# Transformer encoder block with two attention branches and top-4 mixture-of-experts

A Trainium2 kernel in raw Bass, and a series of changes to it. Each change is traced through the code, then its result is given.

The kernel runs the attention part first, then routes 512 rows to 32 experts and processes one (expert, pass) item per loop trip (four on Pool), with at most `CAP` = 96 rows each. Pool gathers an item's rows through a column of `idx` and later adds `ysb` back into `acc` through the same column. PE builds row indices with one-hot matmuls into `idx_ps` (bank 7), and does the expert matmuls on operands that ACT and DVE split into a high and a low part. DVE turns `idx_ps` into `f6` and then a column of `idx`, makes the gates and finishes the activation, while ACT scales the result into `ysb`. All ordering between engines comes from counting semaphores such as `idx_done`, `idx_ready`, `hid_ready`, `hidT_lo`, `gathered` and `scattered`.

## The inputs

The reference program's inputs, by name, type and shape:

~~~text
x: float32 [1, 512, 1024]
g_mix: float32 [1, 1024]
w_in: float32 [1, 1024, 3584]
qa_norm: float32 [1, 64]
ka_norm: float32 [1, 64]
sink_b: float32 [1, 8]
w_branch_a: float32 [1, 512, 1024]
w_branch_b: float32 [1, 512, 1024]
w_out: float32 [1, 1024, 1024]
g_ffn: float32 [1, 1024]
w_router: float32 [1, 1024, 32]
b_router: float32 [1, 32]
w_gate_up: float32 [1, 32, 1024, 2048]
b_gate_up: float32 [1, 32, 2048]
w_down: float32 [1, 32, 1024, 1024]
b_down: float32 [1, 32, 1024]
g_final: float32 [1024]
~~~

## The kernel

This version passes the check below. Parts that the changes do not touch are left out, as marked.

~~~python
import numpy as np
import concourse.bass as bass
from concourse import mybir
from contextlib import ExitStack
SEQ, D, HD = 512, 1024, 64
NT, KD = SEQ // 128, D // 128
E, FF, TOPK = 32, 1024, 4
CAP = 96
PASSES = -(-SEQ // CAP)
EPS = 1e-6
SLOT = 2048
NRAW = 8
NSPLIT = 6
NIN, NIN_SPLIT = 4, 3
NCH = 12
def encoder_block(nc, x, g_mix, w_in, qa_norm, ka_norm, sink_b, w_branch_a, w_branch_b, w_out, g_ffn, w_router,
                  b_router, w_gate_up, b_gate_up, w_down, b_down, g_final, rope, h2buf, acc, bias_parts, out):
    F32, BF16, I32, F32R = mybir.dt.float32, mybir.dt.bfloat16, mybir.dt.int32, mybir.dt.float32r
    ALU, ACT, AX = mybir.AluOpType, mybir.ActivationFunctionType, mybir.AxisListType
    NEG = -1e30
    ROWS = SEQ + CAP
    JOBS = 16
    SCALE = HD ** -0.5
    ctx = ExitStack()
    with ctx:
        def sb(name, shape, dt=F32):
            return ctx.enter_context(nc.sbuf_tensor(name, shape, dt))
        def sem(name):
            return ctx.enter_context(nc.semaphore(name))
        ARENA = (nc.sbuf_usable_end - 196 * 1024) // 32 * 32
        def at(name, kib, shape, dt=F32):
            return nc.alloc_sbuf_tensor_at(name, shape, dt, offset=ARENA + int(kib * 1024))
# ... lines 33 to 59 left out
        WO_RAW, WO_HI = (16, 24, 188, 32), (80, 88, 112, 40)
# ... lines 61 to 75 left out
        XT = at("XT", 178, [128, 2, KD, CAP], F32R)
# ... lines 77 to 94 left out
        idle_neg = sb("idle_neg", [128, 1])
        feats = sb("feats", [128, NT, E, 6], BF16)
        shared = sb("shared", [128, 512])
        rp = shared[:, :].rearrange("p (c t n) -> p c t n", t=4, n=32)
        posx = shared[:, 0:128].rearrange("p (c e) -> p c e", e=E)
        ex = shared[:, 128:256].rearrange("p (c e) -> p c e", e=E)
        onehot = shared[:, 256:448].bitcast(BF16).rearrange("p (c n) -> p c n", n=CAP)
        gains = sb("gains", [128, 2, HD])
        sink = sb("sink", [128, 8])
# ... lines 104 to 114 left out
        rinv = sb("rinv", [128, 4])
        lg = sb("lg", [128, NT, E])
        m8 = sb("m8", [128, 8])
        m8x = sb("m8x", [128, 8])
        repl = sb("repl", [128, E])
        mask = sb("mask", [128, NT, E], BF16)
        negl = sb("negl", [128, NT])
        gsum = sb("gsum", [128, NT])
        cmax = sb("cmax", [128, 1])
        over = sb("over", [128, 8])
        npass = sb("npass", [128, 1])
        items_i = sb("items_i", [128, 2], I32)
        tgt = sb("tgt", [128, NT])
        sel = sb("sel", [96, CAP], BF16)
        f6 = sb("f6", [CAP, 6])
        s1 = sb("s1", [CAP, 1])
        s2 = sb("s2", [CAP, 1])
        idx = sb("idx", [CAP, 4], I32)
        gate_c = sb("gate_c", [CAP, 1])
        assert nc.sbuf_base <= ARENA
        ps = ctx.enter_context(nc.psum_tensor("ps", [128, 8, 512], F32))
        idx_ps = ps[0:CAP, 7, 448:454]
        ADDED = 3 * 16
        x_in = [sem(f"x_in{c}") for c in range(NT)]
        g_mix_in = sem("g_mix_in")
        consts_in = sem("consts_in")
        late_in = sem("late_in")
        chunk_in = [sem(f"chunk_in{s}") for s in range(NIN)]
        wo_in = [sem(f"wo_in{s}") for s in range(4)]
        expert_in = [sem(f"expert_in{s}") for s in range(NCH)]
        in_hi = sem("in_hi")
        in_lo = sem("in_lo")
        in_used = sem("in_used")
        branches_used = sem("branches_used")
        ex_hi = sem("ex_hi")
        ex_lo = sem("ex_lo")
        ex_used = sem("ex_used")
        pool_step = sem("pool_step")
        eps_set = sem("eps_set")
        ident_set = sem("ident_set")
        pool_past = sem("pool_past")
        zero_set = sem("zero_set")
        pool_consts = sem("pool_consts")
        part_mod_set = sem("part_mod_set")
        gcol_ps = sem("gcol_ps")
        gcol_ready = sem("gcol_ready")
        sq_done = sem("sq_done")
        rt_done = sem("rt_done")
        dve_step = sem("dve_step")
        xn_ready = sem("xn_ready")
        hT_ps = sem("hT_ps")
        hT_hi = sem("hT_hi")
        hT_lo = sem("hT_lo")
        proj_ps = sem("proj_ps")
        proj_out = sem("proj_out")
        hs_ready = sem("hs_ready")
        hrt_done = sem("hrt_done")
        rope_done = sem("rope_done")
        qT_ps = sem("qT_ps")
        qT_a = sem("qT_a")
        qT_d = sem("qT_d")
        scores_ps = sem("scores_ps")
        negm_ready = sem("negm_ready")
# ... lines 178 to 195 left out
        wout_ps = sem("wout_ps")
        x1_ready = sem("x1_ready")
        sq2_done = sem("sq2_done")
        rt2_done = sem("rt2_done")
        xn2_ready = sem("xn2_ready")
        rows_stored = sem("rows_stored")
        h2T_ps = sem("h2T_ps")
        h2T_a = sem("h2T_a")
        h2T_d = sem("h2T_d")
        logits_ps = sem("logits_ps")
        lg_ready = sem("lg_ready")
        ex_done = sem("ex_done")
        mask_ready = sem("mask_ready")
        pos_ps = sem("pos_ps")
        route_ready = sem("route_ready")
        items_ready = sem("items_ready")
        bias_in = sem("bias_in")
        bias_ready = sem("bias_ready")
        bias_back = sem("bias_back")
        onehot_ready = sem("onehot_ready")
        idx_done = sem("idx_done")
        idx_ready = sem("idx_ready")
        gathered = sem("gathered")
        scattered = sem("scattered")
        xt_ps = sem("xt_ps")
        xt_hi = sem("xt_hi")
        xt_lo = sem("xt_lo")
        sel_ready = sem("sel_ready")
        gate_ready = sem("gate_ready")
        pair_ps = sem("pair_ps")
        clamp_ready = sem("clamp_ready")
        sig_done = sem("sig_done")
        hid_ready = sem("hid_ready")
        hidT_ps = sem("hidT_ps")
        hidT_hi = sem("hidT_hi")
        hidT_lo = sem("hidT_lo")
        down_begun = sem("down_begun")
        y_ready = sem("y_ready")
# ... lines 234 to 239 left out
        def kp(ap):
            return ap.rearrange("(k p) n -> p k n", p=128)
        IN_CHUNKS, CHUNKS = 14, 18
        chunk_src = [kp(w_in[0, s * 512:(s + 1) * 512, g * 512:(g + 1) * 512]) for g in range(7) for s in range(2)]
        chunk_src += [kp(w[0, :, h * 512:(h + 1) * 512]) for h in range(2) for w in (w_branch_a, w_branch_b)]
        def blocks(t, width):
            return t.rearrange("p (k n) -> p k n", n=width)
        def expert_src(e, s):
            if s < 8:
                half, k2 = s // 4, s % 4
                w = w_gate_up[0, e, k2 * 256:(k2 + 1) * 256, :].rearrange("(p k) (t n) -> p (k t) n", k=2, t=2)
                return w[:, :, half * 512:(half + 1) * 512]
            return w_down[0, e, (s - 8) * 256:(s - 7) * 256, :].rearrange("(p k) n -> p (k n)", k=2)
        def raw_slot(i, s):
            n = (i * NCH + s + NRAW - 2) % NRAW
            return raw[:, n, :] if isinstance(n, int) else raw[:, bass.ds(n, 1), :].rearrange("p one n -> p (one n)")
        def load_expert(sp, i, s, e):
            dst = raw_slot(i, s)
            if s < 8:
                dst = dst.rearrange("p (a n) -> p a n", a=4)
            sp.dma_start(dst, expert_src(e, s)).then_inc(expert_in[s], 16)
        def expert_w(s, part, k, t):
            return split[:, s % NSPLIT, part, (2 * k + t) * 512:(2 * k + t + 1) * 512]
        def window(n):
            return [kb for kb in (n - 1, n, n + 1) if 0 <= kb < NT]
        WW = 384
        block = ctx.enter_context(nc.Block())
        @block.sync
        def _(sp):
# ... lines 269 to 276 left out
            def load_wo(j):
                sp.dma_start(blocks(wo[j][:, :], D), kp(w_out[0, j * 256:(j + 1) * 256, :])).then_inc(wo_in[j], 16)
# ... lines 279 to 291 left out
            sp.wait_ge(wout_ps, 2 * NT)
            sp.wait_ge(scattered, ADDED)
            sp.dma_start(bias_tab[0:96, :], bias_parts).then_inc(bias_back, 16)
            for s in range(4, NRAW):
# ... lines 296 to 301 left out
            with sp.Fori(1, items) as i:
                for s in range(NCH):
                    sp.wait_ge(ex_lo, i * NCH + s - NRAW + 1)
                    load_expert(sp, i, s, i % E)
            sp.wait_ge(scattered, items * 16 + ADDED)
            acc_v = acc[0:SEQ, :].rearrange("(c p) n -> c p n", p=128)
            out_v = out.rearrange("b (c p) n -> (b c) p n", p=128)
# ... lines 309 to 315 left out
        def _(pool):
# ... lines 317 to 329 left out
            g.memset(part_mod[:, :], 999.0)
            g.memset(feats[:, :, :, 2:3], 1.0).then_inc(pool_step, 1)
            pool.wait_ge(pool_step, 2)
            g.affine_select(out=identb[:, :], in_=identb[:, :], compare_op=ALU.not_equal, fill=1.0, base=0,
# ... lines 334 to 347 left out
            g.iota(idle_neg[:, :], pattern=[[0, 1]], base=-SEQ, channel_multiplier=-1,
                   allow_small_or_imprecise_dtypes=True)
            g.iota(feats[:, :, :, 0:1], pattern=[[0, NT], [0, E], [0, 1]], base=0, channel_multiplier=1,
                   allow_small_or_imprecise_dtypes=True)
            g.iota(feats[:, :, :, 1:2], pattern=[[128, NT], [0, E], [0, 1]], base=0, channel_multiplier=0,
                   allow_small_or_imprecise_dtypes=True).then_inc(pool_consts, 1)
            pool.wait_ge(pool_consts, 1)
# ... lines 355 to 358 left out
            pool.wait_ge(zero_set, 1)
            pool.dma_start(h2buf[SEQ:ROWS, :], zeros[:, :]).then_inc(scattered, 16)
            pool.dma_start(acc[SEQ:ROWS, :], zeros[:, :]).then_inc(scattered, 16)
            for q in range(3):
                rows = slice(32 * q, 32 * q + 32)
                pool.dma_start(bias32[rows, 0:2 * FF], b_gate_up[0]).then_inc(bias_in, 16)
                pool.dma_start(bias32[rows, 2 * FF:3 * FF], b_down[0]).then_inc(bias_in, 16)
            pool.wait_ge(bias_in, 96)
            chain = [2]
            def link(ins):
                chain[0] += 1
                ins.then_inc(pool_step, 1)
                pool.wait_ge(pool_step, chain[0])
            part1, part2 = slice(32, 64), slice(64, 96)
            link(g.tensor_copy(bias_new[0:96, :], bias32[0:96, :]))
            for rows in (part1, part2):
# ... lines 375 to 378 left out
            pool.wait_ge(bias_ready, 1)
            pool.dma_start(bias_parts, bias_new[0:96, :]).then_inc(scattered, 16)
            pool.wait_ge(rows_stored, 2 * NT * 16)
            pool.wait_ge(scattered, ADDED)
            def gather(col):
                g.indirect_dma_start(out=xg, out_offset=None, in_=h2buf,
                                     in_offset=bass.IndirectOffsetOnAxis(ap=idx[:, col:col + 1], axis=0)
                                     ).then_inc(gathered, 16)
            pool.wait_ge(idx_ready, 1)
            gather(0)
            pool.wait_ge(items_ready, 1)
            items = pool.value_load(items_i[0:1, 0:1], min_val=E, max_val=E * PASSES)
            with pool.Fori(0, items, 4) as i4:
                for u in range(4):
                    pool.wait_ge(idx_ready, i4 + u + 2)
                    pool.wait_ge(xt_ps, i4 + u + 1)
                    pool.sem_inc(pool_past, 1)
                    gather((u + 1) % 4)
                    pool.wait_ge(scattered, 16 * (i4 + u) + ADDED)
                    pool.wait_ge(y_ready, 2 * (i4 + u) + 3)
                    pool.sem_inc(pool_past, 1)
                    g.indirect_dma_start(out=acc, out_offset=bass.IndirectOffsetOnAxis(ap=idx[:, u:u + 1], axis=0),
                                         in_=ysb, in_offset=None, compute_op=ALU.add).then_inc(scattered, 16)
        @block.scalar
        def _(act):
# ... lines 404 to 418 left out
            def in_split_hi(n):
                if n >= IN_CHUNKS:
                    return
                act.wait_ge(chunk_in[n % NIN], 16 * (n // NIN + 1))
                if n >= NIN_SPLIT:
                    act.wait_ge(in_used, n - NIN_SPLIT + 1)
                a.activation(split[:, n % NIN_SPLIT, 0, :], raw[:, n % NIN, :], ACT.Copy).then_inc(in_hi, 1)
# ... lines 426 to 454 left out
            for grp in range(7):
                if grp == 3:
                    act.wait_ge(scattered, ADDED)
                if grp:
                    in_split_hi(2 * grp + 2)
# ... lines 460 to 477 left out
            def exps(j):
                w = SEQ if j < 8 else WW
                act.wait_ge(negm_ready, j + 1)
                if j >= 2:
                    act.wait_ge(pT_ps, 4 * (j - 1))
                for n in range(4):
                    a.activation(probs[:, j % 2, n, 0:w], ps[:, n, 0:w], ACT.Exp, bias=negm[:, j % 2, n:n + 1],
                                 scale=SCALE, accum_out=psum_p[:, j % 2, n:n + 1]).then_inc(exps_done, 1)
                if j >= 8:
                    a.activation(esink[:, j % 2, :], negm[:, j % 2, :], ACT.Exp,
                                 bias=sink[:, j - 8:j - 7]).then_inc(esink_done, 1)
            def branch_hi(n):
                m = n % NIN
                act.wait_ge(chunk_in[m], 16 * (n // NIN + 1))
                a.activation(br_hi[:, m, :], raw[:, m, :], ACT.Copy).then_inc(br_hi_done, 1)
            def oT_b_hi(p):
                act.wait_ge(oT_out, 5 + p)
                a.activation(oTb_hi[:, p, :], oTb[:, p, :], ACT.Copy).then_inc(oT_hi, 1)
# ... lines 496 to 514 left out
            def wo_split_hi(j):
                act.wait_ge(wo_in[j], 16)
                a.activation(wo_hi[j][:, :], wo[j][:, :], ACT.Copy).then_inc(wo_hi_done, 1)
# ... lines 518 to 525 left out
            def h2T_half(c):
                act.wait_ge(h2T_ps, c + 1)
                if c >= 2:
                    act.wait_ge(logits_ps, c - 1)
                a.activation(h2T[:, c % 2, 0:4, :], ps[:, 0, :].rearrange("p (k n) -> p k n", n=128),
                             ACT.Copy).then_inc(h2T_a, 1)
            def ex_split_hi(i, s):
                act.wait_ge(expert_in[s], (i + 1) * 16)
                act.wait_ge(ex_used, i * NCH + s + 1)
                a.activation(split[:, s % NSPLIT, 0, :], raw_slot(i, s), ACT.Copy).then_inc(ex_hi, 1)
            act_v = acc[0:SEQ, :].rearrange("(c p) n -> c p n", p=128)
            h2_v = h2buf[0:SEQ, :].rearrange("(c p) n -> c p n", p=128)
            def root(c):
                act.wait_ge(x1_ready, 2 * c + 2)
                act.dma_start(act_v[c], xs[:, c, :]).then_inc(rows_stored, 16)
                a.activation(xn2[c], xs[:, c, :], ACT.Square, accum_out=ss[:, c:c + 1]).then_inc(sq2_done, 1)
                act.wait_ge(sq2_done, c + 1)
                a.activation(ss[:, c:c + 1], ss[:, c:c + 1], ACT.Sqrt, bias=eps[:, 0:1],
                             scale=1.0 / D).then_inc(rt2_done, 1)
            def store_rows(c):
                act.wait_ge(xn2_ready, c + 1)
                act.dma_start(h2_v[c], xn2[c]).then_inc(rows_stored, 16)
            def top_exp(c):
                act.wait_ge(lg_ready, c + 1)
                a.activation(ex[:, c, :], lg[:, c, :], ACT.Exp, bias=negl[:, c:c + 1]).then_inc(ex_done, 1)
# ... lines 551 to 575 left out
            def rows_hi(n):
                act.wait_ge(xt_ps, n)
                for t in range(2):
                    last = a.activation(XT[:, 0, 4 * t:4 * t + 4, :],
                                        ps[:, t, 0:4 * CAP].rearrange("p (k n) -> p k n", n=CAP), ACT.Copy)
                last.then_inc(xt_hi, 1)
            def hidden_hi(half, n):
                act.wait_ge(hidT_ps, n)
                a.activation(hidT[:, 0, 4 * half:4 * half + 4, :],
                             ps[:, 6 + half, 0:4 * CAP].rearrange("p (k n) -> p k n", n=CAP),
                             ACT.Copy).then_inc(hidT_hi, 1)
# ... lines 587 to 590 left out
            def act_item(i, nxt):
# ... lines 592 to 611 left out
                act.wait_ge(ex_used, (i + 1) * NCH + NSPLIT)
                act.wait_ge(gate_ready, i + 1)
                act.wait_ge(scattered, 16 * i + ADDED)
                for t in range(2):
                    a.activation(ysb[:, t * 512:(t + 1) * 512], ps[0:CAP, 4 + t, :], ACT.Copy,
                                 scale=gate_c[:, 0:1]).then_inc(y_ready, 1)
            with act.Fori(0, last_item) as i:
                act_item(i, True)
# ... lines 620 to 629 left out
        def _(dve):
            v = nc.vector
            steps = [0]
            def link(ins):
                steps[0] += 1
                ins.then_inc(dve_step, 1)
                dve.wait_ge(dve_step, steps[0])
            for c in range(NT):
                dve.wait_ge(rt_done, c + 1)
# ... lines 639 to 644 left out
            def in_split_lo(n):
                if n >= IN_CHUNKS:
                    return
                dve.wait_ge(in_hi, n + 1)
                v.tensor_tensor(split[:, n % NIN_SPLIT, 1, :], raw[:, n % NIN, :],
                                split[:, n % NIN_SPLIT, 0, :].bitcast(F32), ALU.subtract).then_inc(in_lo, 1)
# ... lines 651 to 661 left out
            for c in range(NT):
# ... lines 663 to 667 left out
                link(v.tensor_tensor(rt1, qk[:, c, 0:768], qk[:, c, 0:768], ALU.mult))
                v.tensor_reduce(hs[:, c, :], rt1.rearrange("p (h n) -> p h n", n=HD), AX.X,
                                ALU.add).then_inc(hs_ready, 1)
                dve.wait_ge(hrt_done, c + 1)
                link(v.reciprocal(hs[:, c, :], hs[:, c, :]))
# ... lines 673 to 678 left out
                for br in range(2):
# ... lines 680 to 689 left out
                    v.tensor_tensor(x1, x1, t2, ALU.subtract)
                    last = v.tensor_tensor(x2, x2, t1, ALU.add)
                last.then_inc(rope_done, 1)
                in_split_lo(2 * c + 9)
# ... lines 694 to 698 left out
            def row_max(j):
                w = SEQ if j < 8 else WW
                dve.wait_ge(scores_ps, j + 1)
                if j:
                    dve.wait_ge(negm_ready, j)
                link(v.reduce_max(mx[:, :], ps[:, 0:4, 0:w], AX.X))
                if j < 8:
                    v.tensor_scalar(negm[:, j % 2, :], mx[:, :], -SCALE, None, ALU.mult).then_inc(negm_ready, 1)
                else:
                    link(v.tensor_scalar(mx[:, :], mx[:, :], SCALE, sink[:, j - 8:j - 7], ALU.mult, ALU.max))
                    v.tensor_scalar(negm[:, j % 2, :], mx[:, :], -1.0, None, ALU.mult).then_inc(negm_ready, 1)
            def diagonals(j):
                dve.wait_ge(exps_done, 4 * j + 4)
                total = psum_p[:, j % 2, :]
                if j >= 8:
                    dve.wait_ge(esink_done, j - 7)
                    link(v.tensor_tensor(total, total, esink[:, j % 2, :], ALU.add))
                if j:
                    dve.wait_ge(diag_ready, j)
# ... lines 718 to 723 left out
            def branch_lo(n):
                m = n % NIN
                dve.wait_ge(br_hi_done, n - IN_CHUNKS + 1)
                v.tensor_tensor(br_lo[:, m, :], raw[:, m, :], br_hi[:, m, :].bitcast(F32),
                                ALU.subtract).then_inc(br_lo_done, 1)
            def oT_b_lo(p):
                dve.wait_ge(oT_hi, 2 + p)
                v.tensor_tensor(oTb_lo[:, p, :], oTb[:, p, :], oTb_hi[:, p, :].bitcast(F32),
                                ALU.subtract).then_inc(oT_lo, 1)
# ... lines 733 to 758 left out
            def merge_lo(c):
                dve.wait_ge(mT_hi_done, c + 1)
                v.tensor_tensor(mT_lo[:, c, :], mT[:, c, :], mT_hi[:, c, :].bitcast(F32),
                                ALU.subtract).then_inc(mT_lo_done, 1)
            def wo_split_lo(j):
                dve.wait_ge(wo_hi_done, j + 1)
                v.tensor_tensor(wo_lo[j][:, :], wo[j][:, :], wo_hi[j][:, :].bitcast(F32),
                                ALU.subtract).then_inc(wo_lo_done, 1)
            for c in range(KD):
# ... lines 768 to 772 left out
                link(v.tensor_tensor(mtmp[:, c % 2, :], gT[:, 8 + c, :], ps[:, b + 1, :], ALU.mult))
                v.tensor_tensor(mT[:, c, :], mT[:, c, :], mtmp[:, c % 2, :], ALU.add).then_inc(merged, 1)
                merge_lo(c)
                if c in (4, 5):
# ... lines 777 to 779 left out
            def residual(n):
                c, t = n // 2, n % 2
                dve.wait_ge(wout_ps, n + 1)
                half = xs[:, c, t * 512:(t + 1) * 512]
                v.tensor_tensor(half, half, ps[:, 4 + n % 4, :], ALU.add).then_inc(x1_ready, 1)
            def norm(c):
                dve.wait_ge(rt2_done, c + 1)
                if c == 0:
                    dve.wait_ge(late_in, 32)
                link(v.reciprocal(rstd[:, c:c + 1], ss[:, c:c + 1]))
                v.scalar_tensor_tensor(out=xn2[c], in0=xs[:, c, :], scalar=rstd[:, c:c + 1], in1=gffn[:, :],
                                       op0=ALU.mult, op1=ALU.mult).then_inc(xn2_ready, 1)
            def h2_out(c):
                dve.wait_ge(h2T_ps, c + 1)
                if c >= 2:
                    dve.wait_ge(logits_ps, c - 1)
                v.tensor_copy(h2T[:, c % 2, 4:8, :],
                              ps[:, 1, :].rearrange("p (k n) -> p k n", n=128)).then_inc(h2T_d, 1)
            def choose(c):
                dve.wait_ge(logits_ps, c + 1)
                link(v.tensor_tensor(lg[:, c, :], ps[:, 2 + c % 2, c * E:(c + 1) * E], brt[:, :], ALU.add))
                if c:
                    dve.wait_ge(mask_ready, c)
# ... lines 803 to 808 left out
            def softmax(c0, c1):
                dve.wait_ge(ex_done, c1)
                dve.wait_ge(mask_ready, c1)
                exs, total = ex[:, c0:c1, :], gsum[:, c0:c1]
                link(v.tensor_tensor(exs, exs, mask[:, c0:c1, :], ALU.mult))
                link(v.tensor_reduce(total, exs, AX.X, ALU.add))
                link(v.reciprocal(total, total))
                link(v.tensor_tensor(exs, exs, total.unsqueeze(2).to_broadcast([128, c1 - c0, E]), ALU.mult))
                for part in range(3, 6):
                    link(v.tensor_copy(feats[:, c0:c1, :, part], exs))
                    if part < 5:
                        link(v.tensor_tensor(exs, exs, feats[:, c0:c1, :, part], ALU.subtract))
            def ex_split_lo(i, s):
                dve.wait_ge(ex_hi, i * NCH + s + 1)
                v.tensor_tensor(split[:, s % NSPLIT, 1, :], raw_slot(i, s), split[:, s % NSPLIT, 0, :].bitcast(F32),
                                ALU.subtract).then_inc(ex_lo, 1)
# ... lines 825 to 846 left out
            link(v.scalar_tensor_tensor(out=posx[:, :, :], in0=ps[:, 4, 0:128].rearrange("p (c e) -> p c e", e=E),
                                        scalar=1024.0, in1=mask[:, :, :], op0=ALU.add, op1=ALU.mult))
            v.tensor_scalar(posx[:, :, :], posx[:, :, :], -1024.0, None, ALU.add).then_inc(route_ready, 1)
            softmax(3, 4)
            dve.wait_ge(route_ready, 1)
            first = steps[0]
            def serve(i, n_link):
                e, b = i % E, i // E
                v.tensor_scalar(tgt[:, :], posx[:, :, bass.ds(e, 1)].rearrange("p c one -> p (c one)"),
                                passoff[:, bass.ds(b, 1)], None, ALU.subtract).then_inc(dve_step, 1)
                dve.wait_ge(dve_step, n_link)
                v.tensor_tensor(onehot, iota_cap[:, :].unsqueeze(1).to_broadcast([128, NT, CAP]),
                                tgt[:, :].unsqueeze(2).to_broadcast([128, NT, CAP]),
                                ALU.is_equal).then_inc(onehot_ready, 1)
            def index(n, n_link, col):
                dve.wait_ge(idx_done, n)
                v.tensor_copy(f6[:, :], idx_ps).then_inc(dve_step, 1)
                dve.wait_ge(dve_step, n_link)
                v.tensor_reduce(s1[:, :], f6[:, 0:2], AX.X, ALU.add)
                v.tensor_tensor(s2[:, :], f6[:, 2:3], idle_neg[0:CAP, :], ALU.mult).then_inc(dve_step, 1)
                dve.wait_ge(dve_step, n_link + 1)
                v.scalar_tensor_tensor(out=idx[:, col], in0=s2[:, :], scalar=idle_row[0:CAP, 0:1], in1=s1[:, :],
                                       op0=ALU.add, op1=ALU.add).then_inc(idx_ready, 1)
            def rows_lo(n):
                dve.wait_ge(xt_hi, n)
                for t in range(2):
                    last = v.tensor_tensor(XT[:, 1, 4 * t:4 * t + 4, :],
                                           ps[:, t, 0:4 * CAP].rearrange("p (k n) -> p k n", n=CAP),
                                           XT[:, 0, 4 * t:4 * t + 4, :].bitcast(F32), ALU.subtract)
                last.then_inc(xt_lo, 1)
            def hidden_lo(half, n):
                dve.wait_ge(hidT_hi, n)
                v.tensor_tensor(hidT[:, 1, 4 * half:4 * half + 4, :],
                                ps[:, 6 + half, 0:4 * CAP].rearrange("p (k n) -> p k n", n=CAP),
                                hidT[:, 0, 4 * half:4 * half + 4, :].bitcast(F32),
                                ALU.subtract).then_inc(hidT_lo, 1)
            serve(0, first + 1)
            index(1, first + 2, slice(0, 1))
            steps[0] = first + 3
            link(v.reduce_max(cmax[:, :], ps[:, 4, 128:160], AX.X))
            link(v.tensor_scalar(over[:, 0:PASSES - 1], passoff[:, 1:PASSES], cmax[:, 0:1], None, ALU.is_lt))
            link(v.tensor_reduce(npass[:, :], over[:, 0:PASSES - 1], AX.X, ALU.add))
            link(v.tensor_scalar(npass[:, :], npass[:, :], 1.0, float(E), ALU.add, ALU.mult))
            v.tensor_scalar(items_i[:, 1:2], npass[:, :], -1.0, None, ALU.add)
            v.tensor_copy(items_i[:, 0:1], npass[:, :]).then_inc(items_ready, 1)
            dve.wait_ge(items_ready, 1)
            last_item = dve.value_load(items_i[0:1, 1:2], min_val=E - 1, max_val=E * PASSES - 1)
            base = steps[0] - 3
            for s in range(1, 5):
                ex_split_lo(0, s)
            rows_lo(1)
            ex_split_lo(0, 5)
            PER = 7
            dve.sem_inc(hid_ready, 1)
            dve.sem_inc(hidT_lo, 1)
            def dve_item(i, nxt):
                at = i * PER + base + 3
                dve.wait_ge(idx_done, i + 1)
                serve(i + 1, at + 1)
                e = i % E
                dve.wait_ge(down_begun, i + 1)
                v.tensor_scalar(sel[:, :], part_mod[0:96, :], erow[0:96, bass.ds(e, 1)], None,
                                ALU.is_equal).then_inc(sel_ready, 1)
                ex_split_lo(i, 6)
                dve.wait_ge(y_ready, 2 * i + 1)
                dve.wait_ge(idx_ready, i + 1)
                v.tensor_reduce(gate_c[:, :], f6[:, 3:6], AX.X, ALU.add).then_inc(gate_ready, 1)
                ex_split_lo(i, 7)
                dve.wait_ge(gate_ready, i + 1)
                dve.wait_ge(scattered, 16 * i + ADDED - 32)
                index(i + 2, at + 2, bass.ds((i + 1) % 4, 1))
                ex_split_lo(i, 8)
                for half in range(2):
                    b = 2 * half
                    dve.wait_ge(pair_ps, 2 * i + half + 1)
                    dve.wait_ge(hid_ready, 2 * i + half + 1)
                    v.tensor_scalar(gc, ps[0:CAP, b, :], 7.0, None, ALU.min).then_inc(clamp_ready, 1)
                    v.tensor_scalar(uc, ps[0:CAP, b + 1, :], 7.0, -7.0, ALU.min, ALU.max).then_inc(dve_step, 1)
                    dve.wait_ge(dve_step, at + (4 if half == 0 else 6))
                    dve.wait_ge(clamp_ready, 2 * i + half + 1)
                    v.scalar_tensor_tensor(out=uc, in0=uc, scalar=1.0, in1=gc, op0=ALU.add,
                                           op1=ALU.mult).then_inc(dve_step, 1)
                    dve.wait_ge(dve_step, at + (5 if half == 0 else 7))
                    dve.wait_ge(sig_done, 2 * i + half + 1)
                    if half == 0:
                        dve.wait_ge(hidT_ps, 2 * i + 1)
                    v.tensor_tensor(hid[:, half * 512:(half + 1) * 512], uc, sg, ALU.mult).then_inc(hid_ready, 1)
                    if half == 0:
                        ex_split_lo(i, 9)
                        ex_split_lo(i, 10)
                        hidden_lo(0, 2 * i + 1)
                        ex_split_lo(i, 11)
                if nxt:
                    ex_split_lo(i + 1, 0)
                hidden_lo(1, 2 * i + 2)
                if nxt:
                    ex_split_lo(i + 1, 1)
                rows_lo(i + 2)
                if nxt:
                    for s in (2, 3, 4, 5):
                        ex_split_lo(i + 1, s)
# ... lines 948 to 959 left out
        def _(pe):
            t_ = nc.tensor
            mm = t_.matmul
            def mm_split(dst, lhsT, rhs, start, stop):
                mm(dst, lhsT(0), rhs(0), start=start, stop=False)
                mm(dst, lhsT(0), rhs(1), start=False, stop=False)
                return mm(dst, lhsT(1), rhs(0), start=False, stop=stop)
            pe.wait_ge(ident_set, 1)
            pe.wait_ge(g_mix_in, 16)
# ... lines 969 to 989 left out
                        def w(part, lo=0, hi=512):
                            at = (k % 4) * 512
                            return split[:, m % NIN_SPLIT, part, at + lo:at + hi]
# ... lines 993 to 1003 left out
            for n in range(12):
# ... lines 1005 to 1009 left out
                for u in range(4):
                    col = (4 * t + u) * 128
                    last = t_.transpose(ps[:, 4 + t, u * 128:(u + 1) * 128], qk[:, c, col:col + 128], ident[:, :])
                last.then_inc(qT_ps, 1)
            pe.wait_ge(qT_a, 6)
# ... lines 1015 to 1017 left out
            def scores(j):
                br, h = j // 8, j % 8
                if j:
                    pe.wait_ge(exps_done, 4 * j)
                r = slice(64 * (h % 2), 64 * (h % 2) + 64)
                q, k = qT[r, 6 * br + h // 2, :], qT[r, 6 * br + 4 + h // 4, :]
                for n in range(NT):
                    qn = q[:, n * 128:(n + 1) * 128]
                    if br == 0:
                        last = mm(ps[:, n, :], qn, k, start=True, stop=True)
                        continue
                    w = window(n)
                    c0 = (w[0] - n + 1) * 128
                    mm(ps[:, n, c0:c0 + 128 * len(w)], qn, k[:, w[0] * 128:(w[-1] + 1) * 128], start=True, stop=False)
                    mm(ps[:, n, 0:128], identb[:, :], (mask_lo if n else mask_all)[:, :], start=False, stop=False)
                    last = mm(ps[:, n, 256:384], identb[:, :], (mask_hi if n < NT - 1 else mask_all)[:, :],
                              start=False, stop=True)
                last.then_inc(scores_ps, 1)
            def values(j):
                br, h = j // 8, j % 8
                pe.wait_ge(diag_ready, j + 1)
                for kb in range(NT):
# ... lines 1040 to 1047 left out
                    for n in (range(NT) if br == 0 else window(kb)):
                        c0 = kb * 128 if br == 0 else (kb - n + 1) * 128
                        last = mm(ps[:, 4 + m % 3, n * 128:(n + 1) * 128], probs[:, j % 2, n, c0:c0 + 128],
                                  diag[:, n, :], start=True, stop=True)
                    last.then_inc(pT_ps, 1)
# ... lines 1053 to 1056 left out
                if br == 0:
                    for kb in range(NT):
                        if kb < 2:
                            pe.wait_ge(pT_a, 2 * j + kb + 1)
                        else:
                            pe.wait_ge(pT_d, 2 * j + kb - 1)
                        last = mm(o, v_sb[:, kb, vc:vc + 64], pT[:, kb, :], start=(kb == 0), stop=(kb == NT - 1))
                else:
                    pe.wait_ge(pT_a, 2 * j + 2)
                    for n in range(NT):
                        pe.wait_ge(pT_d, 2 * j + (1 if n < 2 else 2))
                        w = window(n)
                        for kb in w:
                            last = mm(o[:, n * 128:(n + 1) * 128], v_sb[:, kb, vc:vc + 64],
                                      pT[:, kb, n * 128:(n + 1) * 128], start=(kb == w[0]), stop=(kb == w[-1]))
                last.then_inc(pv_ps, 1)
# ... lines 1073 to 1108 left out
            def out_half(n):
                for j in range(4):
                    out_part(n, j)
            def h2_transpose(c):
                pe.wait_ge(xn2_ready, c + 1)
                if c:
                    pe.wait_ge(h2T_a, c)
                    pe.wait_ge(h2T_d, c)
                for k in range(KD):
                    last = t_.transpose(ps[:, k // 4, (k % 4) * 128:(k % 4 + 1) * 128],
                                        xn2[c][:, k * 128:(k + 1) * 128], ident[:, :])
                last.then_inc(h2T_ps, 1)
            def router(c):
                pe.wait_ge(h2T_a, c + 1)
                pe.wait_ge(h2T_d, c + 1)
                if c >= 2:
                    pe.wait_ge(lg_ready, c - 1)
                for k in range(KD):
                    last = mm(ps[:, 2 + c % 2, c * E:(c + 1) * E], h2T[:, c % 2, k, :], wr[:, k, :],
                              start=(k == 0), stop=(k == KD - 1))
                last.then_inc(logits_ps, 1)
# ... lines 1130 to 1139 left out
            out_half(7)
            pe.wait_ge(wout_ps, 2 * NT)
            pe.sem_inc(ex_used, NSPLIT - 1)
            h2_transpose(2)
            router(1)
            router(2)
            h2_transpose(3)
            router(3)
            for c in range(NT):
                pe.wait_ge(mask_ready, c + 1)
                for d in range(c + 1):
                    mm(ps[:, 4, c * E:(c + 1) * E], (tri if d == c else onesb)[:, :], mask[:, d, :],
                       start=(d == 0), stop=(d == c))
            for d in range(NT):
                last = mm(ps[:, 4, 128:128 + E], onesb[:, :], mask[:, d, :], start=(d == 0), stop=(d == NT - 1))
            last.then_inc(pos_ps, 1)
            def slots(i, n):
                pe.wait_ge(onehot_ready, n)
                pe.wait_ge(hidT_lo, 2 * i - 1)
                for c in range(NT):
                    last = mm(idx_ps, onehot[:, c, :],
                              feats[:, c, bass.ds(i % E, 1), :].rearrange("p one f -> p (one f)"),
                              start=(c == 0), stop=(c == NT - 1))
                last.then_inc(idx_done, 1)
            def rows_in(n):
                pe.wait_ge(gathered, n * 16)
                for k in range(KD):
                    last = t_.transpose(ps[:, k // 4, (k % 4) * CAP:(k % 4 + 1) * CAP],
                                        xg[:, (k // 2) * 256 + k % 2:(k // 2 + 1) * 256:2], ident[0:CAP, 0:CAP])
                last.then_inc(xt_ps, 1)
            pe.wait_ge(onehot_ready, 1)
            for c in range(NT):
                last = mm(idx_ps, onehot[:, c, :], feats[:, c, 0, :], start=(c == 0), stop=(c == NT - 1))
            last.then_inc(idx_done, 1)
            pe.wait_ge(items_ready, 1)
            items = pe.value_load(items_i[0:1, 0:1], min_val=E, max_val=E * PASSES)
            rows_in(1)
            pe.wait_ge(bias_back, 16)
            pe.sem_inc(down_begun, 1)
            pe.sem_inc(hidT_ps, 1)
            with pe.Fori(0, items) as i:
                def hidden_T(half):
                    pe.wait_ge(hid_ready, 2 * i + half + 2)
                    if half:
                        pe.wait_ge(idx_ready, i + 2)
                    for k in range(4):
                        last = t_.transpose(ps[:, 6 + half, k * CAP:(k + 1) * CAP],
                                            hid[:, half * 512 + (k // 2) * 256 + k % 2:
                                                half * 512 + (k // 2 + 1) * 256:2],
                                            ident[0:CAP, 0:CAP])
                    last.then_inc(hidT_ps, 1)
                pe.wait_ge(xt_lo, i + 1)
                for half in range(2):
                    b = 2 * half
                    if half:
                        pe.wait_ge(hid_ready, 2 * i + 1)
                    for s in range(4 * half, 4 * half + 4):
                        pe.wait_ge(ex_lo, i * NCH + s + 1)
                        for k in range(2):
                            for t in range(2):
                                last = mm_split(ps[0:CAP, b + t, :], lambda p: XT[:, p, 2 * (s % 4) + k, :],
                                                lambda p: expert_w(s, p, k, t),
                                                start=(s % 4 == 0 and k == 0), stop=False)
                        last.then_inc(ex_used, 1)
                        if s == 2:
                            slots(i + 1, i + 2)
                        if s == 6:
                            hidden_T(0)
                    pe.wait_ge(sel_ready, i + 1)
                    for t in range(2):
                        col = t * FF + half * 512
                        last = mm(ps[0:CAP, b + t, :], sel[:, :], bias_tab[0:96, col:col + 512], start=False, stop=True)
                    last.then_inc(pair_ps, 1)
                pe.wait_ge(y_ready, 2 * i + 1)
                for t in range(2):
                    col = 2 * FF + t * 512
                    last = mm(ps[0:CAP, 4 + t, :], sel[:, :], bias_tab[0:96, col:col + 512], start=True, stop=False)
                last.then_inc(down_begun, 1)
                for half in range(2):
                    if half:
                        hidden_T(1)
                        rows_in(i + 2)
                    pe.wait_ge(hidT_lo, 2 * i + half + 2)
                    for s in range(8 + 2 * half, 10 + 2 * half):
                        pe.wait_ge(ex_lo, i * NCH + s + 1)
# ... lines 1225 to 1230 left out
_INS = ['x', 'g_mix', 'w_in', 'qa_norm', 'ka_norm', 'sink_b', 'w_branch_a', 'w_branch_b', 'w_out', 'g_ffn', 'w_router',
        'b_router', 'w_gate_up', 'b_gate_up', 'w_down', 'b_down', 'g_final']
def rope_tables():
    grid = 64
    t = np.arange(SEQ)
    inv_ax = np.float32(10000.0) ** (-np.arange(0, HD // 2, 2, dtype=np.float32) / np.float32(HD // 2))
    inv_1d = np.float32(10000.0) ** (-np.arange(0, HD, 2, dtype=np.float32) / np.float32(HD))
    row, col = (t // grid).astype(np.float32), (t % grid).astype(np.float32)
    ax = np.concatenate([row[:, None] * inv_ax, col[:, None] * inv_ax], axis=-1).astype(np.float32)
    d1 = (t.astype(np.float32)[:, None] * inv_1d).astype(np.float32)
    return np.stack([np.cos(ax), np.sin(ax), np.cos(d1), np.sin(d1)], axis=1).astype(np.float32)
def kernel(**inputs):
# ... lines 1243 to 1247 left out
    for name in _INS:
        a = np.ascontiguousarray(inputs[name])
        arrays[f"in_{name}"] = a
        args.append(nc.dram_tensor(f"in_{name}", a.shape, mybir.dt.from_np(a.dtype), kind="ExternalInput").ap())
    tables = rope_tables()
    arrays["rope_tables"] = tables
    args.append(nc.dram_tensor("rope_tables", tables.shape, f32, kind="ExternalInput").ap())
    args.append(nc.dram_tensor("h2_rows", (SEQ + CAP, D), f32, kind="Internal").ap())
    args.append(nc.dram_tensor("sum_rows", (SEQ + CAP, D), f32, kind="Internal").ap())
    args.append(nc.dram_tensor("bias_parts", (E * 3, 3 * D), mybir.dt.bfloat16, kind="Internal").ap())
    args.append(nc.dram_tensor("out", (1, SEQ, D), f32, kind="ExternalOutput").ap())
# ... lines 1259 to 1262 left out
~~~

## The check

Each version is built for the chip and then run in the instruction-level simulator with its race detector on. The run must end, and the outputs must be finite and agree with the reference within bounds. A version can fail by a data race (a PSUM bank conflict among them), a semaphore race, a deadlock, NaN or inf, wrong values, a read of memory that it has not written, or a refusal by the build. The simulator fills memory that was never written with NaN and refuses most reads of bytes that still belong to an earlier tile.

## Change 1, to the kernel above

~~~diff
--- before.py
+++ after.py
@@ -130,6 +130,7 @@
         s1 = sb("s1", [CAP, 1])
         s2 = sb("s2", [CAP, 1])
         idx = sb("idx", [CAP, 4], I32)
+        gates = sb("gates", [CAP, 4])
         gate_c = sb("gate_c", [CAP, 1])
         assert nc.sbuf_base <= ARENA
         ps = ctx.enter_context(nc.psum_tensor("ps", [128, 8, 512], F32))
@@ -863,6 +864,7 @@
                 v.tensor_copy(f6[:, :], idx_ps).then_inc(dve_step, 1)
                 dve.wait_ge(dve_step, n_link)
                 v.tensor_reduce(s1[:, :], f6[:, 0:2], AX.X, ALU.add)
+                v.tensor_reduce(gates[:, col], f6[:, 3:6], AX.X, ALU.add)
                 v.tensor_tensor(s2[:, :], f6[:, 2:3], idle_neg[0:CAP, :], ALU.mult).then_inc(dve_step, 1)
                 dve.wait_ge(dve_step, n_link + 1)
                 v.scalar_tensor_tensor(out=idx[:, col], in0=s2[:, :], scalar=idle_row[0:CAP, 0:1], in1=s1[:, :],
@@ -882,7 +884,10 @@
                                 ALU.subtract).then_inc(hidT_lo, 1)
             serve(0, first + 1)
             index(1, first + 2, slice(0, 1))
-            steps[0] = first + 3
+            serve(1, first + 4)
+            dve.wait_ge(idx_ready, 1)
+            index(2, first + 5, slice(1, 2))
+            steps[0] = first + 6
             link(v.reduce_max(cmax[:, :], ps[:, 4, 128:160], AX.X))
             link(v.tensor_scalar(over[:, 0:PASSES - 1], passoff[:, 1:PASSES], cmax[:, 0:1], None, ALU.is_lt))
             link(v.tensor_reduce(npass[:, :], over[:, 0:PASSES - 1], AX.X, ALU.add))
@@ -901,8 +906,8 @@
             dve.sem_inc(hidT_lo, 1)
             def dve_item(i, nxt):
                 at = i * PER + base + 3
-                dve.wait_ge(idx_done, i + 1)
-                serve(i + 1, at + 1)
+                dve.wait_ge(idx_done, i + 2)
+                serve(i + 2, at + 1)
                 e = i % E
                 dve.wait_ge(down_begun, i + 1)
                 v.tensor_scalar(sel[:, :], part_mod[0:96, :], erow[0:96, bass.ds(e, 1)], None,
@@ -1171,6 +1176,11 @@
             for c in range(NT):
                 last = mm(idx_ps, onehot[:, c, :], feats[:, c, 0, :], start=(c == 0), stop=(c == NT - 1))
             last.then_inc(idx_done, 1)
+            pe.wait_ge(onehot_ready, 2)
+            pe.wait_ge(idx_ready, 1)
+            for c in range(NT):
+                last = mm(idx_ps, onehot[:, c, :], feats[:, c, 1, :], start=(c == 0), stop=(c == NT - 1))
+            last.then_inc(idx_done, 1)
             pe.wait_ge(items_ready, 1)
             items = pe.value_load(items_i[0:1, 0:1], min_val=E, max_val=E * PASSES)
             rows_in(1)
@@ -1181,7 +1191,7 @@
                 def hidden_T(half):
                     pe.wait_ge(hid_ready, 2 * i + half + 2)
                     if half:
-                        pe.wait_ge(idx_ready, i + 2)
+                        pe.wait_ge(idx_ready, i + 3)
                     for k in range(4):
                         last = t_.transpose(ps[:, 6 + half, k * CAP:(k + 1) * CAP],
                                             hid[:, half * 512 + (k // 2) * 256 + k % 2:
@@ -1202,7 +1212,7 @@
                                                 start=(s % 4 == 0 and k == 0), stop=False)
                         last.then_inc(ex_used, 1)
                         if s == 2:
-                            slots(i + 1, i + 2)
+                            slots(i + 2, i + 3)
                         if s == 6:
                             hidden_T(0)
                     pe.wait_ge(sel_ready, i + 1)
~~~

The change adds a `gates` buffer, computes a second index column before the loop, makes `serve` and `slots` run two items ahead, and raises the `idx_ready` wait in `hidden_T` to `i + 3`. Two things are to be checked: whether the `hidT_lo` wait in `slots(i + 2, i + 3)` can be met at `s == 2` of item `i`, and whether `f6` holds item `i`'s gates when `gate_c` is reduced.

In item 0, `slots(i + 2, i + 3)` waits for `hidT_lo` at 2 * 2 - 1 = 3, and `dve.sem_inc(hidT_lo, 1)` has given 1. The next increment is `hidden_lo(0, 2 * i + 1)`, behind DVE's wait for `pair_ps` at 1, which PE posts after the `s` loop it is parked in. That is a closed circle. As for `f6`, the `index(2, ...)` before the loop filled it with item 1's values, so item 0's `gate_c` is wrong, visible only in the outputs.

DVE meets another fault before it reaches that wait. `index(i + 2, at + 2, bass.ds((i + 1) % 4, 1))` asks for `idx_done` at 2, already reached before the loop, and rewrites column 1 of `idx`. Pool, with `idx_ready` at 2 and `xt_ps` at 1, issues `gather(1)`, which reads that column and raises `gathered` to 32. Of the gathers, DVE is ordered only behind the first, through `rows_lo(1)`, hence `rows_in(1)` and `gathered` at 16.

The write races with the gather. Its values repeat the old ones, so a chip would survive this write, but not the circle.

Verdict: it fails with a data race.

Result: the version failed with a data race.

~~~text
RaceCondition: Single-core race (core 0)
WRITE(idx) without proper synchronization with prior op READ(idx) that updates gathered to 32, but this WRITE only waited on gathered >= 16.
Prior Instruction I-525 :  PL DMACopy out=[dt.float32@xg_97_set:[[1024, 96], [1, 1024]]] in=[dt.float32@h2_rows_set:[[1024, 608], [1, 1024]], dt.int32@idx_set+1:[[4, 96], [1, 1]], R[Pool_last_index_523]] queue=qPoolDynamic mode=Copy oob_is_err=True cce_op=AluOpType.bypass single_packet=False ant_dge_precooked=False  update:S[gathered]+=16
[cut]
~~~

## Change 2, to the kernel above

~~~diff
--- before.py
+++ after.py
@@ -130,6 +130,7 @@
         s1 = sb("s1", [CAP, 1])
         s2 = sb("s2", [CAP, 1])
         idx = sb("idx", [CAP, 4], I32)
+        gates = sb("gates", [CAP, 4])
         gate_c = sb("gate_c", [CAP, 1])
         assert nc.sbuf_base <= ARENA
         ps = ctx.enter_context(nc.psum_tensor("ps", [128, 8, 512], F32))
@@ -863,6 +864,7 @@
                 v.tensor_copy(f6[:, :], idx_ps).then_inc(dve_step, 1)
                 dve.wait_ge(dve_step, n_link)
                 v.tensor_reduce(s1[:, :], f6[:, 0:2], AX.X, ALU.add)
+                v.tensor_reduce(gates[:, col], f6[:, 3:6], AX.X, ALU.add)
                 v.tensor_tensor(s2[:, :], f6[:, 2:3], idle_neg[0:CAP, :], ALU.mult).then_inc(dve_step, 1)
                 dve.wait_ge(dve_step, n_link + 1)
                 v.scalar_tensor_tensor(out=idx[:, col], in0=s2[:, :], scalar=idle_row[0:CAP, 0:1], in1=s1[:, :],
@@ -882,7 +884,10 @@
                                 ALU.subtract).then_inc(hidT_lo, 1)
             serve(0, first + 1)
             index(1, first + 2, slice(0, 1))
-            steps[0] = first + 3
+            serve(1, first + 4)
+            dve.wait_ge(idx_ready, 1)
+            index(2, first + 5, slice(1, 2))
+            steps[0] = first + 6
             link(v.reduce_max(cmax[:, :], ps[:, 4, 128:160], AX.X))
             link(v.tensor_scalar(over[:, 0:PASSES - 1], passoff[:, 1:PASSES], cmax[:, 0:1], None, ALU.is_lt))
             link(v.tensor_reduce(npass[:, :], over[:, 0:PASSES - 1], AX.X, ALU.add))
@@ -901,20 +906,20 @@
             dve.sem_inc(hidT_lo, 1)
             def dve_item(i, nxt):
                 at = i * PER + base + 3
-                dve.wait_ge(idx_done, i + 1)
-                serve(i + 1, at + 1)
+                dve.wait_ge(idx_done, i + 2)
+                serve(i + 2, at + 1)
                 e = i % E
                 dve.wait_ge(down_begun, i + 1)
                 v.tensor_scalar(sel[:, :], part_mod[0:96, :], erow[0:96, bass.ds(e, 1)], None,
                                 ALU.is_equal).then_inc(sel_ready, 1)
                 ex_split_lo(i, 6)
                 dve.wait_ge(y_ready, 2 * i + 1)
-                dve.wait_ge(idx_ready, i + 1)
-                v.tensor_reduce(gate_c[:, :], f6[:, 3:6], AX.X, ALU.add).then_inc(gate_ready, 1)
+                v.tensor_copy(gate_c[:, :], gates[:, bass.ds(i % 4, 1)]).then_inc(gate_ready, 1)
                 ex_split_lo(i, 7)
                 dve.wait_ge(gate_ready, i + 1)
-                dve.wait_ge(scattered, 16 * i + ADDED - 32)
-                index(i + 2, at + 2, bass.ds((i + 1) % 4, 1))
+                dve.wait_ge(idx_ready, i + 2)
+                dve.wait_ge(scattered, 16 * i + ADDED - 16)
+                index(i + 3, at + 2, bass.ds((i + 2) % 4, 1))
                 ex_split_lo(i, 8)
                 for half in range(2):
                     b = 2 * half
@@ -1155,7 +1160,7 @@
             last.then_inc(pos_ps, 1)
             def slots(i, n):
                 pe.wait_ge(onehot_ready, n)
-                pe.wait_ge(hidT_lo, 2 * i - 1)
+                pe.wait_ge(hidT_lo, 2 * i - 3)
                 for c in range(NT):
                     last = mm(idx_ps, onehot[:, c, :],
                               feats[:, c, bass.ds(i % E, 1), :].rearrange("p one f -> p (one f)"),
@@ -1170,6 +1175,11 @@
             pe.wait_ge(onehot_ready, 1)
             for c in range(NT):
                 last = mm(idx_ps, onehot[:, c, :], feats[:, c, 0, :], start=(c == 0), stop=(c == NT - 1))
+            last.then_inc(idx_done, 1)
+            pe.wait_ge(onehot_ready, 2)
+            pe.wait_ge(idx_ready, 1)
+            for c in range(NT):
+                last = mm(idx_ps, onehot[:, c, :], feats[:, c, 1, :], start=(c == 0), stop=(c == NT - 1))
             last.then_inc(idx_done, 1)
             pe.wait_ge(items_ready, 1)
             items = pe.value_load(items_i[0:1, 0:1], min_val=E, max_val=E * PASSES)
@@ -1202,7 +1212,7 @@
                                                 start=(s % 4 == 0 and k == 0), stop=False)
                         last.then_inc(ex_used, 1)
                         if s == 2:
-                            slots(i + 1, i + 2)
+                            slots(i + 2, i + 3)
                         if s == 6:
                             hidden_T(0)
                     pe.wait_ge(sel_ready, i + 1)
~~~

The change runs `serve`, `slots` and `index` one item further ahead, with a second index made before the loop, and takes `gate_c` from a new four-column `gates`. Two things are to be checked: whether the `idx_ready` wait in `hidden_T` keeps its writes to bank 7 apart from the copy of `idx_ps`, and whether the `scattered` wait protects the `idx` column that `index` overwrites.

`idx_ready` is 2 before the loop and item `i`'s `index(i + 3, ...)` raises it to `i + 3`, so the `i + 2` in `hidden_T` is met without item `i`'s copy. The line above it decides: `hid_ready` starts at 1 and gains 2 per item, so `2 * i + 3` comes only from the second `hid` of item `i`. On DVE that follows `index`, which holds at `dve.wait_ge(dve_step, n_link)` until the copy has finished. The copy itself waits for `idx_done` at `i + 3`, item `i`'s `slots`, which waited for `hidT_lo` at `2 * i + 1`, past the previous item's reads of bank 7.

`index` writes column `(i + 2) % 4`, last used by item `i - 2`. Pool completes one scatter before issuing the next, so `scattered` at `16 * i + ADDED - 16` covers items 0 to `i - 2`. `rows_lo(i + 1)` already followed item `i`'s gather, and item `i + 1` gathers from another column. `gates[:, bass.ds(i % 4, 1)]` was filled before the loop or two items earlier.

Verdict: it passes the check.

Result: the version passed the check.

## Change 3, on top of change 2

~~~diff
--- before.py
+++ after.py
@@ -1191,7 +1191,7 @@
                 def hidden_T(half):
                     pe.wait_ge(hid_ready, 2 * i + half + 2)
                     if half:
-                        pe.wait_ge(idx_ready, i + 2)
+                        pe.wait_ge(idx_ready, i + 3)
                     for k in range(4):
                         last = t_.transpose(ps[:, 6 + half, k * CAP:(k + 1) * CAP],
                                             hid[:, half * 512 + (k // 2) * 256 + k % 2:
~~~

The change raises the `idx_ready` count that `hidden_T(1)` waits for from `i + 2` to `i + 3`. Two things are to be checked: whether `idx_ready` can reach `i + 3` in every item without work that follows `hidden_T(1)`, and whether that count places the copy of `idx_ps` to `f6` before the transposes into bank 7.

`idx_ready` is 2 when the loop begins, and each `dve_item` calls `index(i + 3, ...)` once, outside any `if nxt`, so item `i` raises it to `i + 3`. `hidden_T(1)` already waits for `hid_ready` at `2 * i + 3`, which the second `hid` of item `i` gives. DVE's program has the write of `idx` before that `hid`, so every wait ahead of the write has passed by then. In particular `idx_done` at `i + 3` comes from `slots(i + 2, i + 3)` at `s == 2`, which PE issues before `hidden_T(1)`. The new count therefore needs no PE work from beyond the wait, and no circle forms.

Inside `index`, `v.tensor_copy(f6[:, :], idx_ps)` adds to `dve_step`, and `dve.wait_ge(dve_step, n_link)` holds the next steps until it is done. The write of `idx[:, col]`, which adds to `idx_ready`, follows a second such wait. Count `i + 3` is item `i`'s own write, so its copy has left bank 7 before the transposes into `ps[:, 6 + half, ...]` with `half` = 1.

Verdict: it passes the check.

Result: the version passed the check.
